# A change to a kernel

A Trainium2 kernel in raw Bass. Each change is traced through the code before it is run; then its result is given, and at the end why.

## The inputs

From the reference program:

~~~python
D_MODEL = 1024
BATCH = 1
SEQ = 512
DEPTH = 1
DEC_BATCH = 1
DEC_SEQ = 512
PAST_LEN = 128
D_MIX = D_MODEL
ATT_HEADS = 8
Q_LORA = 256
KV_LORA = 128
NOPE_DIM = 64
ROPE_DIM = 32
V_DIM = 64
QK_DIM = NOPE_DIM + ROPE_DIM
ATT_WIDTH = ATT_HEADS * V_DIM
HG_HEADS = 4
HG_KEY = 128
HG_VAL = 128
HG_KW = HG_HEADS * HG_KEY
HG_WIDTH = HG_HEADS * HG_VAL
D_FF = 4 * D_MODEL
PLE_DIM = 256
Q_BLOCK = 128
CHUNK = 64
ROPE_THETA = 10000.0
EPS = 1e-6
IN_SIZES = (Q_LORA, KV_LORA, ROPE_DIM, HG_KW, HG_KW, HG_KW, HG_WIDTH, HG_WIDTH)
IN_COLS = sum(IN_SIZES)
IN_SPLITS = tuple(int(s) for s in np.cumsum(IN_SIZES)[:-1])
kernel_name = 'hymba_mla_hgrn2_bidir_encoder'
_drawn_inputs = setup_inputs
def setup_inputs(seed: int = 0) -> dict:
    key = jax.random.key(seed)
    ks = jax.random.split(key, 22)
    f32 = jnp.float32
    def nrm(k, shape, scale):
        return jax.random.normal(k, shape, f32) * scale
    def gain(k, shape):
        return 1.0 + 0.01 * jax.random.normal(k, shape, f32)
    return {
        'x_prompt': nrm(ks[0], (BATCH, SEQ, D_MODEL), 1.0),
        'x_sample': nrm(ks[1], (DEC_BATCH, DEC_SEQ, D_MODEL), 1.0),
        'p_prompt': nrm(ks[2], (DEPTH, BATCH, SEQ, PLE_DIM), 1.0),
        'p_sample': nrm(ks[3], (DEPTH, DEC_BATCH, DEC_SEQ, PLE_DIM), 1.0),
        'norm_mix_pre': gain(ks[4], (DEPTH, D_MODEL)),
        'w_in': nrm(ks[5], (DEPTH, D_MODEL, IN_COLS), D_MODEL ** -0.5),
        'q_norm': gain(ks[6], (DEPTH, Q_LORA)),
        'w_uq': nrm(ks[7], (DEPTH, Q_LORA, ATT_HEADS * QK_DIM), Q_LORA ** -0.5),
        'kv_norm': gain(ks[8], (DEPTH, KV_LORA)),
        'w_ukv': nrm(ks[9], (DEPTH, KV_LORA, ATT_HEADS * (NOPE_DIM + V_DIM)), KV_LORA ** -0.5),
        'att_out_norm': gain(ks[10], (DEPTH, ATT_WIDTH)),
        'hg_lb': nrm(ks[11], (2, DEPTH, HG_KW), 0.5),
        'hg_out_norm': gain(ks[12], (DEPTH, HG_WIDTH)),
        'w_o': nrm(ks[13], (DEPTH, D_MIX, D_MODEL), D_MIX ** -0.5),
        'norm_mix_post': gain(ks[14], (DEPTH, D_MODEL)),
        'norm_mlp_pre': gain(ks[15], (DEPTH, D_MODEL)),
        'w_up': nrm(ks[16], (DEPTH, D_MODEL, D_FF), D_MODEL ** -0.5),
        'w_down': nrm(ks[17], (DEPTH, D_FF, D_MODEL), D_FF ** -0.5),
        'norm_mlp_post': gain(ks[18], (DEPTH, D_MODEL)),
        'w_ple': nrm(ks[19], (DEPTH, PLE_DIM, D_MODEL), PLE_DIM ** -0.5),
        'w_ple_gate': nrm(ks[20], (DEPTH, D_MODEL, D_MODEL), D_MODEL ** -0.5),
        'norm_ple': gain(ks[21], (DEPTH, D_MODEL)),
    }
def setup_inputs(seed=0):
    import zlib
    import numpy as np
    out = dict(_drawn_inputs(seed))
    spreads = {}
    factors = {'norm_mix_pre': 5.705,
     'q_norm': 22.994,
     'kv_norm': 18.524,
     'att_out_norm': 200.0,
     'hg_out_norm': 40.702,
     'norm_mix_post': 38.855,
     'norm_mlp_pre': 139.894,
     'norm_mlp_post': 189.742,
     'norm_ple': 200.0}
    for name, (base, spread) in spreads.items():
        noise = np.random.default_rng([zlib.crc32(name.encode()), seed]).standard_normal(out[name].shape)
        drawn = base * np.exp(spread * noise) if base else spread * noise
        out[name] = __import__('jax').numpy.asarray(drawn.astype(out[name].dtype))
    for name, factor in factors.items():
        out[name] = (out[name] * factor).astype(out[name].dtype)
    return out
~~~

## The kernel

This version passes the check below. Parts that the changes do not touch are left out, as marked.

~~~python
from contextlib import ExitStack
import numpy as np
import concourse.bass as bass
from concourse import mybir
F32 = mybir.dt.float32
F32R = mybir.dt.float32r
I32 = mybir.dt.int32
U8 = mybir.dt.uint8
ALU = mybir.AluOpType
ACT = mybir.ActivationFunctionType
AX = mybir.AxisListType
P = 128
BANK = 512
BANKS = 8
SEQ = 512
T = 1024
TT = T // P
# ... lines 18 to 20 left out
Q_LORA, KV_LORA, ROPE, NOPE, VD = 256, 128, 32, 64, 64
QK = NOPE + ROPE
AH = 8
HH = 4
# ... lines 25 to 27 left out
EPS = 1e-6
CHUNKS = SEQ // P
LEVELS = 7
# ... lines 31 to 37 left out
def trunk_kernel(nc, x, p, norm_mix_pre, w_in, w_uq, w_ukv, att_out_norm, hg_lb, hg_out_norm,
                 w_o, norm_mix_post, norm_mlp_pre, w_up, w_down, norm_mlp_post, w_ple, w_ple_gate, norm_ple,
                 rope_cos, rope_sin, latent_gain, y):
    with ExitStack() as top:
        def sem(ctx, name):
            return ctx.enter_context(nc.semaphore(name))
        def sb(ctx, name, shape, dt=F32, side="left"):
            return ctx.enter_context(nc.sbuf_tensor(name, shape, dt, side=side))
        def row(v):
            return v[0:1, :].to_broadcast([P, v.shape[1]]) if v.shape[0] == 1 else v
        ps = top.enter_context(nc.psum_tensor("ps", [P, BANKS, BANK], F32))
        ident = sb(top, "ident", [P, P])
        ones = sb(top, "ones", [P, P])
        minus_half = sb(top, "minus_half", [P, 32])
# ... lines 52 to 61 left out
        latent = sb(top, "latent", [P, 3, T])
        k_rope = sb(top, "k_rope", [ROPE, T])
        front_at = nc.sbuf_base
        def at(name, shape, dt, offset):
            return nc.alloc_sbuf_tensor_at(name, shape, dt, offset=offset)
# ... lines 67 to 74 left out
        v_att = at("v_att", [P, TT, AH * VD], F32, v_at)
        stat_at = a_at + 65536
        assert stat_at + 2048 <= x_at
        placed, job_dve, job_act, gains_in = (sem(top, n) for n in ("placed", "job_dve", "job_act", "gains_in"))
        JOBS_DVE, JOBS_ACT = 4 + 16 + 4, 16 + 4
# ... lines 80 to 86 stand in the diff
            banks_x = {("v", 0): [0, 1, 2, 3], ("q", 0): [4, 5], ("f", 0): [6, 7], ("b", 0): [0, 1], ("v", 1): [2, 3, 6, 7],
                       ("hg", 0): [2, 3, 0, 1], ("hg", 1): [2, 3, 0, 1], ("rope", 0): [0, 1]}
            for j in range(HH):
# ... lines 90 to 95 stand in the diff
            chunks = [(unit, c) for unit in units for c in range(8 if unit[0] in wide else 4)]
            XTILES, XPAIRS, XAHEAD = len(tiles_x), 3, 2
            SIGMOIDS = [unit for unit in units if unit[0] in ("q", "f", "b", "hg")]
            ended, count = {}, 0
            for unit, c in chunks:
# ... lines 101 to 105 left out
                elif c in (1, 3):
                    for i in range(2 if c == 3 else 1):
                        count += 1
                        ended["bank", unit, i] = count
                    ended["tile", tile_at[unit, c // 2]] = count
            slots = [("kq", 0), ("kq", 1)] + [("lv", l, g) for l in range(LEVELS) for g in range(2)]
# ... lines 112 to 125 stand in the diff
            def columns(unit):
                kind, j = unit
                if kind == "lat":
                    return j * P, P
                if kind == "rope":
                    return 3 * P, ROPE
                if kind in ("q", "f", "b"):
                    return LATENT + "qfb".index(kind) * HH * P + j * P, P
                return LATENT + 3 * HH * P + (kind == "hg") * BANK, BANK
            def weight_x(n):
                unit, c = tiles_x[n]
                base, width = columns(unit)
                if unit[0] in wide:
                    return w_in[c * P:(c + 1) * P, base:base + width]
                return w_in[c * 4 * P:(c + 1) * 4 * P, base:base + width].rearrange("(k p) c -> p k c", p=P)
# ... lines 141 to 143 left out
            scratch_at = h_low_at - 53248
            pair_at = front_at
            wx_high = [at(f"wx_high{i}", [P, BANK], F32R, pair_at_byte + 2048 * i) for i in range(2)]
            wx_low = [at(f"wx_low{i}", [P, BANK], F32R, pair_at_byte + 4096 + 2048 * i) for i in range(2)]
# ... lines 148 to 154 stand in the diff
                for i, n in enumerate(("lb_raw", "lb_exp", "lb_inv", "lb_soft", "lb", "lb_rest")))
            z = at("hg_z", [P, 3, T], F32, total_at_byte + 16384)
            sig = at("sig", [P, 2, BANK], F32, gain_at_byte)
            x_tile = at("x_tile", [P, TT, D], F32, scratch_at)
            xn = at("xn", [P, 2, D], F32, scratch_at + 32768)
            junk = at("junk", [P, D], F32, scratch_at + 40960)
            s_index, t_index, s_xor_t = (at(n, [P, P], I32, scratch_at + 45056 + 512 * i)
                                         for i, n in enumerate(("s_index", "t_index", "s_xor_t")))
            level_of = at("level_of", [P, LEVELS, P], I32, scratch_at + 46592)
            kk = at("kk", [P, 2, 2, SEQ], F32, scratch_at)
            qq = at("qq", [P, 2, 2, SEQ], F32, scratch_at + 8192)
            k_pick = at("k_pick", [P, 2, 2, SEQ], F32, scratch_at + 16384)
            k_sum = at("k_sum", [P, 2, SEQ], F32, scratch_at + 24576)
            totals = at("totals", [P, 2, 2 * SEQ], F32, scratch_at + 28672)
            scores = at("scores", [P, 2, CHUNKS, P], F32, scratch_at + 36864)
# ... lines 170 to 177 stand in the diff
            wkv = at("wkv", [P, 2, AH * VD], F32, scratch_at + 4096)
            q_rope = at("q_rope", [P, 2, T], F32, scratch_at + 8192)
            wq = at("wq", [P, 2, AH * QK], F32, scratch_at + 16384)
            rot = at("rot", [P, T], F32, scratch_at + 22528)
# ... lines 182 to 185 left out
            def halves(buf, g, l, query, chunk=0, chunks=CHUNKS, forward_first=False):
                size = 1 << l
                first, step = (SEQ, size - SEQ) if query else (0, SEQ + size)
                if forward_first:
                    first, step = (size, SEQ - size)
                return bass.AP(buf[:, :, :, :].tensor, g * 2 * SEQ + first + chunk * P,
                               [[part, P], [2 * size, chunks * P // (2 * size)], [step, 2], [1, size]])
            def factors(g, l, query):
                if l == 0:
                    tensor, width, base, dirs = z[:, :, :].tensor, 3 * T, T + g * SEQ, T
                else:
                    tensor, width, base, dirs = totals[:, :, :].tensor, 4 * SEQ, g * 2 * SEQ + total_at(l), SEQ >> l
                first, step = (0, dirs + 1) if query else (1, dirs - 1)
                return bass.AP(tensor, base + first, [[width, P], [2, SEQ >> (l + 1)], [step, 2], [0, 1 << l]])
            loaded = [sem(top, f"x_w_loaded{i}") for i in range(RAW)]
            x_loaded = [sem(top, f"x_loaded{i}") for i in range(TT)]
            (w_high_made, w_low_made, done, gain_loaded, zeroed, consts, indexed, xored, shifted, masked, squared,
             mean_made, rstd_made, xn_made, transposed, high_made, split, lb_loaded, lb_step, sig_made, lat_made,
             v_act, v_dve, z_made, hg_made) = (
                 sem(top, "x_" + n) for n in (
                     "w_high", "w_low", "done", "gain_loaded", "zeroed", "consts", "indexed", "xored", "shifted",
# ... lines 207 to 215 stand in the diff
                 "kt_full", "kt_made", "kv_full", "state_made", "o_full", "o_read", "k_picked"))
            k_decayed = [sem(top, "hg_k_decayed0"), sem(top, "hg_k_decayed1")]
            def sig_index(unit, i):
                return sum(4 if s[0] == "hg" else 2 for s in SIGMOIDS[:SIGMOIDS.index(unit)]) + i
            def sig_taken(engine, n):
                unit = [(s, i) for s in SIGMOIDS for i in range(4 if s[0] == "hg" else 2)][n]
                (kind, j), i = unit
                if kind == "hg":
# ... lines 224 to 226 left out
            def bank_read(pe, unit, i):
                kind, j = unit
                if kind == "v":
                    pe.wait_ge(v_dve if i % 2 else v_act, 2 * j + i // 2 + 1)
                elif kind == "q":
                    pe.wait_ge(z_made, 6 * j + i + 1)
# ... lines 233 to 239 stand in the diff
                    pe.wait_ge(lat_made, 2 * (j + 3 * (kind == "rope")) + i + 1)
            q_scale = float(QK) ** -0.5
# ... lines 242 to 244 left out
            jobs += [("v", i, 0) for i in range(TT)]
# ... lines 246 to 251 left out
            def sp_front(sp):
                def load(n):
# ... lines 254 to 258 left out
                    width = columns(unit)[1]
# ... lines 260 to 264 left out
                sp.dma_start(lgain[:, :], latent_gain).then_inc(lgain_loaded, 16)
# ... lines 266 to 273 left out
                last = HH - 1
                uq = w_uq.rearrange("(k p) (h c) -> p k h c", p=P, h=AH)
                ukv = w_ukv.rearrange("p (h two c) -> p h two c", h=AH, two=2)
                sp.wait_ge(level_full, (last + 1) * 2 * L1)
# ... lines 278 to 282 left out
                sp.wait_ge(kt_full, 4 * (last + 1))
# ... lines 284 to 293 left out
                sp.dma_start(gain[:, 0:HH * HK], row(hg_out_norm)).then_inc(gains_in, 16)
                sp.dma_start(gain[:, HH * HK:], row(att_out_norm)).then_inc(gains_in, 16)
                sp.wait_ge(w_low_made, XTILES)
                sp.wait_ge(k_roped, 1)
                sp.dma_start(k_t4[NOPE:QK, :, :], k_rope[:, :].unsqueeze(1).broadcast_to([ROPE, AH, T])).then_inc(placed, 16)
            def pool_front(pool):
# ... lines 300 to 310 left out
                def root(t):
                    pool.wait_ge(mean_made, t + 1)
                    pool.tensor_tensor(rstd[:, t:t + 1], mean[:, t:t + 1], minus_half[:, 0:1],
                                       ALU.pow).then_inc(rstd_made, 1)
                def keys_of(j, g):
# ... lines 316 to 322 left out
                    pool.tensor_tensor(k_sum[:, g, :], kk[:, g, 0, :], kk[:, g, 1, :],
                                       ALU.add).then_inc(k_sum_made, 1)
# ... lines 325 to 346 left out
                pool.memset(ident[:, :], 0.0).then_inc(zeroed, 1)
                pool.memset(minus_half[:, :], -0.5).then_inc(consts, 1)
# ... lines 349 to 351 left out
                pool.memset(ones[:, :], 1.0).then_inc(consts, 1)
# ... lines 353 to 361 left out
                for t in range(4, TT):
# ... lines 363 to 369 left out
                        totals_of(0, (k - 4) // 2)
                for j in range(HH):
# ... lines 372 to 382 stand in the diff
                            if slot[0] == "o":
                                totals_of(j + 1, slot[1])
# ... lines 385 to 387 left out
            def act_front(act):
# ... lines 389 to 411 left out
                def evict(unit):
                    kind, j = unit
                    for i, bank in enumerate(banks_x[unit]):
# ... lines 415 to 419 left out
                        elif kind in ("lat", "rope"):
                            half = slice(i * BANK, (i + 1) * BANK)
                            out = latent[:, j, half] if kind == "lat" else k_rope[:, half]
                            act.activation(out, ps[0:out.shape[0], bank, :], ACT.Copy).then_inc(lat_made, 1)
                        else:
# ... lines 425 to 427 left out
                            else:
                                act.wait_ge(xn_made, TT)
                            act.activation(sig[:, n % 2, :], ps[:, bank, :], ACT.Sigmoid).then_inc(sig_made, 1)
                def pick_keys(j, l, g):
# ... lines 432 to 434 left out
                        act.wait_ge(k_made, j * 2 + g + 1)
                    if l >= 2:
# ... lines 437 to 442 stand in the diff
                square(1)
                square(2)
# ... lines 445 to 464 left out
                late = [units[unit_at["q", 1] - 1]]
                for j in range(HH):
# ... lines 467 to 477 stand in the diff
                            g = slot[1]
                            for d in range(2):
# ... lines 480 to 482 left out
                        elif slot[0] == "o":
                            g = slot[1]
                            act.wait_ge(o_full, 2 * j + g + 1)
                            act.activation(recur[:, CHUNKS * g:CHUNKS * (g + 1), j, :],
                                           ps[:, 4 + g, :].rearrange("p (c v) -> p c v", c=CHUNKS),
# ... lines 488 to 493 stand in the diff
                                high(tile_at[unit, k if unit[0] in wide else k // 2] + XAHEAD)
                            if k == (7 if unit[0] in wide else 3):
# ... lines 496 to 498 left out
                for n, (kind, m, h) in enumerate(jobs):
                    if kind in "qk":
                        act.wait_ge(job_full, n + 1)
                        out = (q_t if kind == "q" else k_t4)[0:NOPE, 2 * m, HALVES[h]]
                        act.activation(out, ps[0:NOPE, n % BANKS, :], ACT.Copy,
                                       scale=q_scale if kind == "q" else 1.0).then_inc(job_act, 1)
                    elif kind == "v" and m % 2:
                        act.wait_ge(job_full, n + 1)
                        act.activation(v_att[:, m, :], ps[:, n % BANKS, :], ACT.Copy).then_inc(job_act, 1)
            def dve_front(dve):
                def mean_of(t):
                    dve.wait_ge(squared, t + 1)
                    dve.tensor_scalar(mean[:, t:t + 1], ssq[:, t:t + 1], 1.0 / D, EPS, ALU.mult,
                                      ALU.add).then_inc(mean_made, 1)
# ... lines 513 to 525 left out
                def evict(unit):
                    kind, j = unit
                    for i, bank in enumerate(banks_x[unit]):
# ... lines 529 to 539 left out
                        elif kind in ("f", "b"):
# ... lines 541 to 545 left out
                            dve.tensor_scalar(z[:, 1 + d, half], sig[:, n % 2, :], lb_rest[:, col], lb[:, col],
                                              ALU.mult, ALU.add).then_inc(z_made, 1)
                        elif kind == "hg":
                            n = sig_index(unit, i)
                            dve.wait_ge(sig_made, n + 1)
                            if j == 0 and i == 0:
                                dve.wait_ge(k_decayed[1], (HH - 1) * LEVELS + 1)
# ... lines 553 to 589 left out
                def states(j, g):
                    for i in range(3):
                        for d in range(2):
# ... lines 593 to 599 left out
                                dve.wait_ge(total_made, j * (2 * LEVELS) + (g + 1) * LEVELS)
                            col = total_at(LEVELS) + CHUNKS * d + (i if d == 0 else CHUNKS - 1 - i)
                            dve.scalar_tensor_tensor(out=state[:, g, d, i, :], in0=state[:, g, d, i - 1, :],
# ... lines 603 to 619 stand in the diff
                dve.wait_ge(indexed, 2)
                dve.tensor_tensor(s_xor_t[:, :], s_index[:, :], t_index[:, :], ALU.bitwise_xor).then_inc(xored, 1)
                dve.wait_ge(xored, 1)
# ... lines 623 to 635 left out
                dve.tensor_scalar(lb_rest[:, :], lb[:, :], -1.0, 1.0, ALU.mult, ALU.add).then_inc(lb_step, 1)
# ... lines 637 to 665 left out
                for j in range(HH):
                    for slot in slots:
                        if slot == ("kq", 0) and j:
                            queries_of(j, 0)
                            queries_of(j, 1)
                        if slot[0] == "kq":
# ... lines 672 to 682 stand in the diff
                            evict(unit)
                        late = [unit for unit, k in placed_x[j, slot] if k == (7 if unit[0] in wide else 3)]
# ... lines 685 to 688 left out
                for n, (kind, m, h) in enumerate(jobs):
                    bank = ps[:, n % BANKS, :]
                    if kind == "q_rope":
                        dve.wait_ge(job_full, n + 1)
                        dve.wait_ge(o_full, 2 * HH)
                        buf, out = rot[:, HALVES[h]], q_rope[:, m, HALVES[h]]
# ... lines 695 to 705 left out
                        dve.tensor_tensor(out, out, buf, ALU.add).then_inc(q_roped, 1)
                        roped += 1
                        if roped == 4:
                            dve.wait_ge(q_roped, 4)
                            dve.wait_ge(lat_made, 8)
                            kr, kt = k_rope[:, :], rot[0:ROPE, :]
                            dve.stream_shuffle(kt, kr, swap).then_inc(rope_step, 1)
# ... lines 713 to 719 left out
                            dve.tensor_tensor(kr, kr, kt, ALU.add).then_inc(k_roped, 1)
                    elif kind in "qk":
                        dve.wait_ge(job_full, n + 1)
# ... lines 723 to 725 left out
                    elif m % 2 == 0:
                        dve.wait_ge(job_full, n + 1)
                        dve.tensor_copy(v_att[:, m, :], bank).then_inc(job_dve, 1)
            def pe_front(pe):
                last_unit = {}
                def chunk(unit, k):
# ... lines 732 to 749 left out
                    n, width = tile_at[unit, k // 2], columns(unit)[1]
# ... lines 751 to 763 left out
                def free(unit, i):
                    bank = banks_x[unit][i]
                    if bank in last_unit:
                        before, n = last_unit[bank]
                        bank_read(pe, before, n)
                    elif bank >= 4:
                        pe.wait_ge(split, 2 * (TT - 2 + (bank - 4) // 2) + bank % 2 + 1)
                    last_unit[bank] = (unit, i)
                def turn(t):
# ... lines 773 to 775 left out
                    for b in range(2):
                        for k in range(4):
                            last = pe.transpose(ps[:, 4 + 2 * (t % 2) + b, k * P:(k + 1) * P],
                                                xn[:, t % 2, (4 * b + k) * P:(4 * b + k + 1) * P], ident[:, :])
                        last.then_inc(transposed, 1)
                def own(j, g):
# ... lines 782 to 786 left out
                    for ch in range(CHUNKS):
                        cols = slice(g * SEQ + ch * P, g * SEQ + (ch + 1) * P)
                        last = pe.matmul(ps[:, 4 + g, ch * P:(ch + 1) * P], k_sum[:, g, ch * P:(ch + 1) * P],
                                         z[:, 0, cols], start=True, stop=True)
                    last.then_inc(level_full, 1)
                def level(j, l, g):
# ... lines 793 to 798 left out
                    for ch in range(CHUNKS):
                        last = pe.matmul(ps[:, 4 + g, ch * P:(ch + 1) * P], k_pick[:, g, l % 2, ch * P:(ch + 1) * P],
                                         halves(qq, g, l, True, ch, 1), start=True, stop=True)
                    last.then_inc(level_full, 1)
                def keys_turned(j, g):
# ... lines 804 to 811 left out
                    for d in range(2):
                        for i in range(3):
                            ch = i if d == 0 else CHUNKS - 1 - i
                            last = pe.transpose(ps[:, 6 + d, i * P:(i + 1) * P], kk[:, g, d, ch * P:(ch + 1) * P],
                                                ident[:, :])
                        last.then_inc(kt_full, 1)
                def products(j, g):
# ... lines 819 to 823 left out
                    for d in range(2):
                        pe.wait_ge(kt_made, 4 * j + (4 if g else d + 1))
                        for i in range(3):
                            ch = i if d == 0 else CHUNKS - 1 - i
                            last = pe.matmul(ps[:, (6 if g else 4) + d, i * P:(i + 1) * P], k_t[:, g, d, i, :],
                                             hg_vg[:, 0, CHUNKS * g + ch, j * HK:(j + 1) * HK], start=True, stop=True)
                        last.then_inc(kv_full, 1)
                def outputs(j, g):
                    pe.wait_ge(state_made, 12 * j + 6 * g + 6)
                    pe.wait_ge(q_decayed, j * (2 * LEVELS) + 2 * (LEVELS - 1) + g + 1)
                    for ch in range(CHUNKS):
                        out = ps[:, 4 + g, ch * P:(ch + 1) * P]
                        cols = slice(ch * P, (ch + 1) * P)
                        parts = [(qq[:, g, 0, cols], state[:, g, 0, ch - 1, :])] if ch else []
                        parts += [(qq[:, g, 1, cols], state[:, g, 1, 2 - ch, :])] if ch < 3 else []
                        pe.matmul(out, scores[:, g, ch, :], hg_vg[:, 0, CHUNKS * g + ch, j * HK:(j + 1) * HK],
                                  start=True, stop=False)
                        for n, (query, entry) in enumerate(parts):
# ... lines 842 to 858 stand in the diff
                        before, i = last_unit[n]
                        bank_read(pe, before, i)
                    elif n < 6:
                        pe.wait_ge(o_read, 2 * (HH - 1) + n - 4 + 1)
                    elif n < BANKS:
                        pe.wait_ge(state_made, 12 * HH)
# ... lines 865 to 869 left out
                    if kind == "v":
                        return pe.matmul(out, latent[:, 2, m * P:(m + 1) * P], wkv[:, 1, :], start=True, stop=True)
                    if kind == "k":
                        return pe.matmul(out, wkv[:, 0, m * P:(m + 1) * P], latent[:, 2, HALVES[h]], start=True, stop=True)
                    first = m * P + (AH * NOPE if kind == "q_rope" else 0)
                    for k in range(2):
                        last = pe.matmul(out, wq[:, k, first:first + P], latent[:, k, HALVES[h]], start=k == 0, stop=k == 1)
                    return last
# ... lines 878 to 883 left out
                        turn(4 + n)
                step = {"kq": own, "lv": level, "kt": keys_turned, "kv": products, "o": outputs}
# ... lines 886 to 895 stand in the diff
                    product_of(n, kind, m, h).then_inc(job_full, 1)
            return sp_front, act_front, pool_front, dve_front, pe_front
        def back_of():
# ... lines 899 to 907 left out
            first = [sum(depth[seg[0]] for seg in segs[:s]) for s in range(len(segs) + 1)]
# ... lines 909 to 925 left out
            before = {(0, 1): [(0, 4)], (0, 2): [(0, 5)], (0, 3): [(0, 6)], (0, 4): [(0, 7)],
# ... lines 927 to 998 left out
            (s_full, top_made, p_made, pt_full, pt_dve, pt_act, pv_done, inverted, o_read, hg_squared, hg_summed, hg_mean_made,
             hg_rstd_made, hg_scaled, hg_gated, hg_done) = (
                 sem(top, "p5_" + n) for n in (
                     "s_full", "top_made", "p_made", "pt_full", "pt_dve", "pt_act", "pv_done", "inverted", "o_read",
                     "hg_squared", "hg_summed", "hg_mean", "hg_rstd", "hg_scaled", "hg_gated", "hg_done"))
            loaded = [sem(top, f"y_w_loaded{i}") for i in range(RING)]
            (high_made, low_made, done, x_loaded, post_in, pre_in, mlp_in, ple_in, p_in, squared6, mean6_made,
             rstd6_made, scaled6, a_high_made, a_split, squared7, evicted, sum7_made, rstd7_made, added7, squared7x,
             mean7x_made, rstd7x_made, tile7_made, relu_act, relu_dve, hid_high_made, hid_squared, hid_made, summed) = (
                 sem(top, "y_" + n) for n in (
# ... lines 1009 to 1012 left out
            (squared8, mean8_made, rstd8_made, scaled8, added8, p_high_made, p_split, gate_made, product, squared9,
             sum9_made, rstd9_made, scaled9, added9, stored) = (
                 sem(top, "y_" + n) for n in ("squared8", "mean8", "rstd8", "scaled8", "added8", "p_high", "p_split",
# ... lines 1016 to 1043 left out
            def turn(pe, stage, t):
                bank = turn_bank[stage][t] if stage < 3 else t
                if stage == 0:
                    pe.wait_ge(scaled6, t + 1)
                    pe.wait_ge(hg_done, t + 1)
                    if t == 4:
                        pe.wait_ge(o_read, TT)
# ... lines 1051 to 1070 left out
                else:
                    pe.wait_ge(p_in, 16)
                    pe.wait_ge(a_split, 48)
                    for i in range(4):
                        last = pe.transpose(ps[:, bank, i * P:(i + 1) * P],
                                            p_tile[:, 4 * (t % 2) + i, t // 2 * P:(t // 2 + 1) * P], ident[:, :])
                    last.then_inc(done, 1)
                    return
                for part in range(2):
                    for i in range(4):
# ... lines 1081 to 1085 left out
                        last = pe.transpose(ps[:, bank + part, i * P:(i + 1) * P], src, ident[:, :])
                    last.then_inc(done, 1)
            def act_attention(act):
                for s in range(STEPS + 3):
# ... lines 1090 to 1105 left out
                    if h == 2 and t < TT:
                        if t:
                            act.wait_ge(hg_summed, t)
                        act.activation(square_hg[:, :], recur[:, t, :, :].rearrange("p h v -> p (h v)"),
                                       ACT.Square).then_inc(hg_squared, 1)
# ... lines 1111 to 1117 left out
                act.wait_ge(squared6, TT)
                act.wait_ge(hg_summed, TT)
            def norm_square(act, t):
# ... lines 1121 to 1123 left out
                act.activation(square_att[:, :], att_out[:, t, :], ACT.Square, accum_out=ssq6[:, t:t + 1]).then_inc(squared6, 1)
            def pool_attention(pool):
                def norm_root(t):
                    pool.wait_ge(mean6_made, t + 1)
                    pool.tensor_tensor(rstd6[:, t:t + 1], mean6[:, t:t + 1], minus_half[:, 0:1], ALU.pow).then_inc(rstd6_made, 1)
                for t in range(TT):
                    cols = slice(t * HH, (t + 1) * HH)
                    pool.wait_ge(hg_mean_made, t + 1)
                    pool.tensor_tensor(hg_rstd[:, cols], hg_mean[:, cols], minus_half[:, 0:HH], ALU.pow).then_inc(hg_rstd_made, 1)
# ... lines 1133 to 1137 left out
            def dve_attention(dve):
# ... lines 1139 to 1146 left out
                def norm_mean(t):
                    dve.wait_ge(squared6, t + 1)
                    dve.tensor_scalar(mean6[:, t:t + 1], ssq6[:, t:t + 1], 1.0 / HW, EPS, ALU.mult, ALU.add).then_inc(mean6_made, 1)
# ... lines 1150 to 1153 left out
                def hgrn_norm(t, part):
                    tile = recur[:, t, :, :]
                    cols = slice(t * HH, (t + 1) * HH)
                    if part == 0:
                        dve.wait_ge(hg_squared, t + 1)
                        dve.tensor_reduce(hg_ssq[:, cols], square_hg[:, :].rearrange("p (h v) -> p h v", h=HH), AX.X,
                                          ALU.add).then_inc(hg_summed, 1)
                        dve.wait_ge(hg_summed, t + 1)
                        dve.tensor_scalar(hg_mean[:, cols], hg_ssq[:, cols], 1.0 / HK, EPS, ALU.mult,
                                          ALU.add).then_inc(hg_mean_made, 1)
# ... lines 1164 to 1204 left out
            def pe_attention(pe):
# ... lines 1206 to 1208 left out
                for s in range(STEPS + 2):
# ... lines 1210 to 1215 left out
                    if 1 <= s <= STEPS:
# ... lines 1217 to 1220 left out
                        for k in range(QT):
                            last = pe.transpose(ps[:, 2 + r % 2, k * P:(k + 1) * P], prob[:, r % 2, k * P:(k + 1) * P],
                                                ident[:, :])
                        last.then_inc(pt_full, 1)
                    if s >= 2:
# ... lines 1226 to 1230 left out
                        for k in range(QT):
                            last = pe.matmul(ps[:, 4 + tr % 2, hr * VD:(hr + 1) * VD], prob_t[:, r % 2, k, :],
                                             v_att[:, tr // QT * QT + k, hr * VD:(hr + 1) * VD], start=k == 0, stop=k == QT - 1)
                        last.then_inc(pv_done, 1)
                    if h == 3 and 2 <= t < 6:
                        turn(pe, 0, t - 2)
            def sp_tail(sp):
# ... lines 1238 to 1262 left out
                sp.wait_ge(stored, 16 * TT)
            def act_tail(act):
# ... lines 1265 to 1289 left out
                def hid_high_of(s, q, n):
# ... lines 1291 to 1293 left out
                    act.activation(hid_high[:, m, half * BANK:(half + 1) * BANK], relu[:, n % RELUS, :],
                                   ACT.Square).then_inc(hid_high_made, 1)
# ... lines 1296 to 1406 left out
            def pool_tail(pool):
                def root_of(mean_made, mean, rstd, rstd_made, t):
                    pool.wait_ge(mean_made, t + 1)
                    pool.tensor_tensor(rstd[:, t:t + 1], mean[:, t:t + 1], minus_half[:, 0:1],
                                       ALU.pow).then_inc(rstd_made, 1)
# ... lines 1412 to 1431 left out
            def dve_tail(dve):
# ... lines 1433 to 1440 left out
                def sum7_of(t):
                    dve.wait_ge(squared7, 8 * (t // 4) + 4 + t % 4 + 1)
                    dve.scalar_tensor_tensor(out=sum7[:, t:t + 1], in0=ssq7a[:, t:t + 1], scalar=D * EPS,
                                             in1=ssq7b[:, t:t + 1], op0=ALU.add, op1=ALU.add).then_inc(sum7_made, 1)
# ... lines 1445 to 1618 left out
            def pe_tail(pe):
# ... lines 1620 to 1685 left out
                for kind, a, b in steps:
# ... lines 1687 to 1690 left out
                    n, last_k, width = first[a] + b, depth[segs[a][0]] - 1, len(banks_of(a))
# ... lines 1692 to 1761 left out
~~~

## The check

Each version is built for the chip and then run in the instruction-level simulator with its race detector on. The run must end, and the outputs must be finite and agree with the reference within bounds. A version can fail by a data race, a semaphore race, a deadlock, NaN or inf, wrong values, a read of memory that it has not written, or a refusal by the build. The simulator fills memory that was never written with NaN and refuses most reads of bytes that still belong to an earlier tile.

## Change 1, to the kernel above

~~~diff
--- before.py
+++ after.py
@@ -80,7 +80,7 @@
         def front_of():
             units = [("v", 0), ("q", 0), ("f", 0), ("b", 0), ("v", 1)]
             fill = [[("q", 1), ("f", 1), ("b", 1), ("lat", 0)], [("q", 2), ("f", 2), ("b", 2), ("lat", 1)],
-                    [("q", 3), ("f", 3), ("b", 3), ("lat", 2), ("rope", 0)], [("hg", 0), ("hg", 1)]]
+                    [("lat", 2), ("q", 3), ("f", 3), ("b", 3), ("rope", 0)], [("hg", 0), ("hg", 1)]]
             for j in range(HH):
                 units += fill[j]
             unit_at = {unit: u for u, unit in enumerate(units)}
@@ -90,6 +90,7 @@
                 banks_x["lat", j] = [2, 3]
                 if j:
                     banks_x["q", j], banks_x["f", j], banks_x["b", j] = [0, 1], [2, 3], [0, 1]
+            banks_x["lat", 2], banks_x["b", 3] = [0, 1], [2, 3]
             wide = ("v", "hg")
             tiles_x = [(unit, c) for unit in units for c in range(8 if unit[0] in wide else 2)]
             tile_at = {tile: n for n, tile in enumerate(tiles_x)}
@@ -112,14 +113,12 @@
             slots += [("kt", 0), ("kt", 1), ("kv", 0), ("kv", 1), ("o", 0), ("o", 1)]
             after = {("kt", 0): 1, ("kv", 1): 1}
             after.update({slot: 2 for slot in slots if slot[0] == "lv" and slot[2] == 1})
-            more = {("kq", 1): 1, ("kt", 1): 1, ("o", 0): 1, ("o", 1): 1}
-            last_head = {slot: 2 for slot in slots if slot[0] == "lv" and slot[2] == 1 and slot[1]}
-            last_head.update({(kind, g): 1 for kind in ("kt", "kv") for g in range(2)})
+            more = {("kv", 0): 1, ("kt", 1): 1, ("o", 0): 1, ("o", 1): 1}
             first_chunk = chunks.index((fill[0][0], 0))
             placed_x, taken = {}, first_chunk
             for j in range(HH):
                 for slot in slots:
-                    n = (last_head if j == HH - 1 else after).get(slot, 0) + (more.get(slot, 0) if j == 2 else 0)
+                    n = after.get(slot, 0) + (more.get(slot, 0) if j == 2 else 0)
                     placed_x[j, slot] = chunks[taken:taken + n]
                     taken += n
             assert taken == len(chunks)
@@ -148,7 +147,7 @@
             wx_high.append(at("wx_high2", [P, BANK], F32R, pair_at))
             wx_low.append(at("wx_low2", [P, BANK], F32R, pair_at + 2048))
             small_at = pair_at + 4096
-            assert small_at + 512 <= scratch_at
+            assert small_at + 528 <= scratch_at
             ssq, mean, rstd = (at(n, [P, TT], F32, small_at + 32 * i) for i, n in enumerate(("ssq", "mean", "rstd")))
             lb_raw, lb_exp, lb_inv, lb_soft, lb, lb_rest = (
                 at(n, [P, 2 * HH], F32, small_at + 128 + 32 * i)
@@ -170,8 +169,10 @@
             k_t = at("k_t", [P, 2, 2, 3, P], F32, scratch_at + 40960)
             state = at("state", [P, 2, 2, 3, P], F32, scratch_at + 47104)
             latent_sq = at("latent_sq", [P, 3, T], F32, scratch_at + 40960)
-            sum_banks, HALVES = [2, 3, 0, 1], [slice(0, BANK), slice(BANK, 2 * BANK)]
-            l_mean = [latent_sq[:, 2 * m, h * BANK:(h + 1) * BANK] for m in range(2) for h in range(2)]
+            diag = at("diag", [P, 2 * TT, P], F32, scratch_at + 40960)
+            SUM_BANK, SPREAD_BANKS, HALVES = 3, [0, 1], [slice(0, BANK), slice(BANK, 2 * BANK)]
+            l_mean = at("l_mean", [P, 2 * TT], F32, small_at + 400)
+            l_rstd = at("l_rstd", [P, 2 * TT], F32, small_at + 464)
             lgain = at("lgain", [P, 3], F32, small_at + 384)
             cos = at("cos", [P, SEQ], F32, scratch_at)
             sin = at("sin", [P, SEQ], F32, scratch_at + 2048)
@@ -207,9 +208,9 @@
                      "masked", "squared", "mean", "rstd", "xn", "transposed", "high", "split", "lb_loaded", "lb_step",
                      "sig", "lat", "v_act", "v_dve", "z", "hg"))
             (lgain_loaded, latent_squared, sums_full, l_mean_made, l_rstd_made, normed, p4_loaded, rope_step, q_roped, k_roped,
-             job_full) = (sem(top, "p4_" + n) for n in (
+             job_full, q_sq_added, l_mean_first, diag_made, spread_full) = (sem(top, "p4_" + n) for n in (
                  "lgain_loaded", "squared", "sums_full", "mean", "rstd", "normed", "loaded", "rope_step", "q_roped",
-                 "k_roped", "full"))
+                 "k_roped", "full", "q_sq_added", "mean_first", "diag", "spread"))
             (k_made, k_sum_made, total_made, q_made, level_full, level_read, q_decayed, kt_full, kt_made,
              kv_full, state_made, o_full, o_read, k_picked) = (sem(top, "hg_" + n) for n in (
                  "k_made", "k_sum_made", "total_made", "q_made", "level_full", "level_read", "q_decayed",
@@ -233,7 +234,9 @@
                 elif kind in ("f", "b"):
                     pe.wait_ge(sig_made, sig_index(unit, i) + 1)
                 elif kind == "sums":
-                    pe.wait_ge(l_mean_made, i + 1)
+                    pe.wait_ge(l_mean_made, 1)
+                elif kind == "spread":
+                    pe.wait_ge(normed, (2 * i + 2, 5 + i)[j])
                 elif kind == "hg":
                     pe.wait_ge(hg_made, 4 * j + i + 1)
                 else:
@@ -372,11 +375,14 @@
                     for slot in slots:
                         if slot[0] == "lv" and slot[2] == 1:
                             decay_keys(j, slot[1])
-                            if j == HH - 1 and slot[1] in (1, 2):
-                                for n in (2 * slot[1] - 2, 2 * slot[1] - 1):
-                                    pool.wait_ge(l_mean_made, n + 1)
-                                    pool.tensor_tensor(l_mean[n], l_mean[n], minus_half[:, 0:1].broadcast_to([P, BANK]),
-                                                       ALU.pow).then_inc(l_rstd_made, 1)
+                            if j == 2 and slot[1] == 1:
+                                pool.wait_ge(latent_squared, 2)
+                                pool.tensor_tensor(latent_sq[:, 0, :], latent_sq[:, 0, :], latent_sq[:, 1, :],
+                                                   ALU.add).then_inc(q_sq_added, 1)
+                            if j == 2 and slot[1] == 2:
+                                pool.wait_ge(l_mean_made, 1)
+                                pool.tensor_tensor(l_rstd[:, :], l_mean[:, :], minus_half[:, 0:2 * TT],
+                                                   ALU.pow).then_inc(l_rstd_made, 1)
                         if j < HH - 1:
                             if slot[0] == "kt":
                                 keys_of(j + 1, slot[1])
@@ -437,6 +443,9 @@
                         act.wait_ge(level_full, j * (2 * L1) + 2 * (l - 1) + g + 1)
                     act.activation(k_pick[:, g, l % 2, :].rearrange("p (b h t) -> p b h t", h=2, t=1 << l),
                                    halves(kk, g, l, False), ACT.Copy).then_inc(k_picked, 1)
+                def latent_square(m):
+                    act.wait_ge(lat_made, 2 * m + 2)
+                    act.activation(latent_sq[:, m, :], latent[:, m, :], ACT.Square).then_inc(latent_squared, 1)
                 act.wait_ge(lb_step, 1)
                 act.activation(lb_exp[:, :], lb_exp[:, :], ACT.Exp).then_inc(lb_step, 1)
                 square(0)
@@ -467,11 +476,10 @@
                     for slot in slots:
                         if slot[0] == "kq" and j:
                             pick_keys(j, 0, slot[1])
-                            if slot[1] and j == HH - 1:
+                            if slot[1] and j == 2:
                                 act.wait_ge(o_full, 2 * j)
-                                for m in range(3):
-                                    act.wait_ge(lat_made, 2 * m + 2)
-                                    act.activation(latent_sq[:, m, :], latent[:, m, :], ACT.Square).then_inc(latent_squared, 1)
+                                latent_square(0)
+                                latent_square(1)
                         elif slot[0] == "lv" and slot[1] < LEVELS - 1:
                             pick_keys(j, slot[1] + 1, slot[2])
                         elif slot[0] == "kt":
@@ -488,6 +496,8 @@
                                            ACT.Copy).then_inc(o_read, 1)
                         for unit in late:
                             evict(unit)
+                            if unit == ("lat", 2):
+                                latent_square(2)
                         late = []
                         for unit, k in placed_x[j, slot]:
                             if unit[0] in wide or k % 2 == 0:
@@ -603,17 +613,21 @@
                                                      scalar=totals[:, g, col:col + 1], in1=bank, op0=ALU.mult,
                                                      op1=ALU.add).then_inc(state_made, 1)
                 def latent_means():
-                    for n, width in ((0, Q_LORA), (1, Q_LORA), (2, KV_LORA), (3, KV_LORA)):
-                        dve.wait_ge(sums_full, n + 1)
-                        dve.tensor_scalar(l_mean[n], ps[:, sum_banks[n], :], 1.0 / width, EPS, ALU.mult,
-                                          ALU.add).then_inc(l_mean_made, 1)
+                    dve.wait_ge(sums_full, 1)
+                    for n, width in ((0, Q_LORA), (1, KV_LORA)):
+                        dve.tensor_scalar(l_mean[:, n * TT:(n + 1) * TT], ps[:, SUM_BANK, n * TT:(n + 1) * TT], 1.0 / width,
+                                          EPS, ALU.mult, ALU.add).then_inc(l_mean_made if n else l_mean_first, 1)
+                def latent_diag(n):
+                    if n == 0:
+                        dve.wait_ge(l_rstd_made, 1)
+                    dve.tensor_scalar(diag[:, n, :], ident[:, :], l_rstd[:, n:n + 1], None, ALU.mult).then_inc(diag_made, 1)
                 def latent_scaled(m, h):
-                    n = 2 * (m == 2) + h
-                    dve.wait_ge(l_rstd_made, n + 1)
-                    dve.wait_ge(lgain_loaded, 16)
-                    dve.wait_ge(latent_squared, m + 1)
+                    dve.wait_ge(spread_full, 2 * (m == 2) + h + 1)
+                    if m == 0 and h == 0:
+                        dve.wait_ge(lgain_loaded, 16)
+                        dve.wait_ge(latent_squared, 3)
                     dve.scalar_tensor_tensor(out=latent[:, m, HALVES[h]], in0=latent[:, m, HALVES[h]],
-                                             scalar=lgain[:, m:m + 1], in1=l_mean[n], op0=ALU.mult,
+                                             scalar=lgain[:, m:m + 1], in1=ps[:, SPREAD_BANKS[h], :], op0=ALU.mult,
                                              op1=ALU.mult).then_inc(normed, 1)
                 dve.wait_ge(lb_loaded, 16)
                 dve.tensor_tensor(lb_exp[:, :], lb_raw[:, :], lb_raw[:, :], ALU.subtract).then_inc(lb_step, 1)
@@ -672,11 +686,17 @@
                             own_scores(j, slot[1])
                         elif slot[0] == "lv":
                             level(j, slot[1], slot[2])
-                            if j == HH - 1 and slot == ("lv", 1, 0):
+                            if j == 2 and slot == ("lv", 3, 0):
                                 latent_means()
-                            if j == HH - 1 and slot[1] in (4, 5) and slot[2]:
-                                for m, h in ((0, 0), (0, 1), (1, 0)) if slot[1] == 4 else ((1, 1), (2, 0), (2, 1)):
+                            if j == 2 and slot == ("lv", 4, 0):
+                                for n in range(2 * TT):
+                                    latent_diag(n)
+                            if j == 2 and slot == ("lv", 5, 1):
+                                for m, h in ((0, 0), (1, 0), (0, 1), (1, 1)):
                                     latent_scaled(m, h)
+                            if j == 2 and slot == ("lv", 6, 1):
+                                for h in range(2):
+                                    latent_scaled(2, h)
                         elif slot[0] == "kv":
                             states(j, slot[1])
                         for unit in late:
@@ -842,17 +862,25 @@
                             last = pe.matmul(out, query, entry, start=False, stop=n == len(parts) - 1)
                     last.then_inc(o_full, 1)
                 def latent_sums():
-                    for n, parts in ((0, (0, 1)), (1, (0, 1)), (2, (2,)), (3, (2,))):
-                        free_for_sums(n)
-                        pe.wait_ge(latent_squared, max(parts) + 1)
-                        for m in parts:
-                            last = pe.matmul(ps[:, sum_banks[n], :], ones[:, :], latent_sq[:, m, HALVES[n % 2]],
-                                             start=m == parts[0], stop=m == parts[-1])
-                        last.then_inc(sums_full, 1)
-                def free_for_sums(n):
-                    before, i = last_unit[sum_banks[n]]
+                    before, i = last_unit[SUM_BANK]
                     bank_read(pe, before, i)
-                    last_unit[sum_banks[n]] = (("sums", 0), n)
+                    last_unit[SUM_BANK] = (("sums", 0), 0)
+                    pe.wait_ge(q_sq_added, 1)
+                    pe.wait_ge(latent_squared, 3)
+                    for n, m in ((0, 0), (1, 2)):
+                        for t in range(TT):
+                            last = pe.matmul(ps[:, SUM_BANK, n * TT + t:n * TT + t + 1], latent_sq[:, m, t * P:(t + 1) * P],
+                                             ones[:, 0:1], start=True, stop=True)
+                    last.then_inc(sums_full, 1)
+                def latent_spread(n):
+                    for h in range(2):
+                        before, i = last_unit[SPREAD_BANKS[h]]
+                        bank_read(pe, before, i)
+                        last_unit[SPREAD_BANKS[h]] = (("spread", n), h)
+                        first = n * TT + h * 4
+                        pe.wait_ge(diag_made, first + 4)
+                        pe.matmul(ps[:, SPREAD_BANKS[h], :], ones[:, :], diag[:, first:first + 4, :].rearrange("p n t -> p (n t)"),
+                                  start=True, stop=True).then_inc(spread_full, 1)
                 def product_of(n, kind, m, h):
                     out = ps[:, n % BANKS, :]
                     if n < 4:
@@ -886,10 +914,14 @@
                 for j in range(HH):
                     for slot in slots:
                         step[slot[0]](j, *slot[1:])
-                        if j == HH - 1 and slot == ("lv", 0, 1):
+                        if j == 2 and slot == ("lv", 2, 1):
                             latent_sums()
+                        if j == 2 and slot == ("lv", 6, 1):
+                            latent_spread(1)
                         for unit, k in placed_x[j, slot]:
                             chunk(unit, k)
+                        if j == 2 and slot == ("lv", 4, 1):
+                            latent_spread(0)
                 pe.wait_ge(normed, 6)
                 pe.wait_ge(p4_loaded, 16 * 8)
                 for n, (kind, m, h) in enumerate(jobs):
~~~

### Trace

1. Hunks in order.
 - Units: `("lat", 2)` moves to the front of `fill[2]`. `banks_x["lat", 2]` becomes [0, 1] and `banks_x["b", 3]` becomes [2, 3].
 - Placement: `last_head` goes, and `more` uses `("kv", 0)` in place of `("kq", 1)`.
 - Space: the small region grows to 528 bytes. New `diag`, `l_mean` and `l_rstd`; `SUM_BANK` is 3 and `SPREAD_BANKS` is [0, 1].
 - Semaphores: `q_sq_added`, `l_mean_first`, `diag_made`, `spread_full`. `bank_read` gets new `sums` and `spread` cases.
 - Pool: an add and one `pow` in head 2. ACT: squares in head 2.
 - DVE: means, 16 diagonals and six scalings in head 2. PE: sums at `("lv", 2, 1)`, spreads at `("lv", 4, 1)` and `("lv", 6, 1)`.

2. Does `assert taken == len(chunks)` hold? The fills have 16, 16, 20 and 16 chunks, 68 in all. `after` gives 1 + 1 + 7·2 = 16 per head, 64 over four heads, and `more` adds 4. It holds. In head 2 the pairs are: lat2 at lv0 and lv1; q3 at lv2 and lv3; f3 at lv4 and lv5; b3 0,1 at lv6. Then b3 2 is at kt0, b3 3 at kt1, and the rope chunks at kv0, kv1, o0, o1. In head 3, hg0 takes lv0 to lv3 and hg1 takes lv4 to lv6, kt0 and kv1.

3. Space. `lgain` ends at small_at + 396, `l_mean` covers 400..464 and `l_rstd` 464..528, 16 floats each. They do not touch the printed small buffers. The value of `scratch_at - small_at` hangs on left-out lines, so the assert at 528 cannot be totalled.

4. Overlays. Relative to `scratch_at`, `diag` covers 40960..49152. `latent_sq[:, 0:2]` is the same range and `latent_sq[:, 2]` is 49152..53248. `k_t` is 40960..47104 and `state` 47104..53248. Can a square hit head 1's `k_t` or `state`? ACT first runs `act.wait_ge(o_full, 2 * j)`, value 4, so both outputs of heads 0 and 1 are finished. `latent_square(2)` comes later on ACT. Closed.

5. Can `diag` overwrite squares still being read? DVE waits `sums_full` 1, incremented by the last of 16 matmuls; the Trainium skill's tensor engine page says matmuls complete in program order. PE itself had waited `q_sq_added` 1 and `latent_squared` 3, so Pool's read of square 1 is also finished. Then can `k_t` of head 2 overwrite `diag`? The shown PE order puts `latent_spread(1)` at lv 6,1 before `keys_turned(2, 0)`, whose transposes raise `kt_full`. The first waits of the `k_t` copies are left out, but their data comes from those transposes. State writes likewise follow the products. No clash appears.

6. Arithmetic. A sum matmul takes [128 channels, 128 tokens] against `ones[:, 0:1]` and writes one column, token per partition. Group 0 uses the sum of squares 0 and 1 with divisor 256; group 1 uses square 2 with 128. Each column has `start=True, stop=True`, so clearing the bank's bits harms no column already written. `minus_half[:, 0:16]` fits its 32 columns. `diag[p, n, p]` is the rstd of token 128n + p for group 0, and of token 128(n - 8) + p for group 1. `ones` against four diagonals gives out[i, 128t + p] = rstd, N = 512, exactly one bank. The `scalar_tensor_tensor` has just one PSUM tensor input, and Pool touches only SBUF. Legal and equal to the old formula.

7. Bank 3. Its last user before the sums is lat 1, i = 1: wait `lat_made` 4. The next is f3 at lv 4,1, which waits `l_mean_made` 1. Only the second mean raises that; is the first mean's read of bank 3, and its write that Pool reads, covered? The Trainium skill's PSUM page calls the VectorE queue strict FIFO, and its vector page says the next op does not start until the pipe empties, but adds that this is no visibility fence. The two means touch disjoint columns and the semaphore is on the later op, so this is the ordering already assumed by every cumulative DVE count. It closes on that assumption, with a small remainder.

8. Banks 0 and 1: b2, lat2, q3, spread 0, spread 1, rope, hg.
 - q3 waits `lat_made` 5 and 6, from ACT's evict at lv 2,0.
 - Spread 0 waits `z_made` 19 and 20, raised by q3's evict on DVE at lv 4,0.
 - Spread 1 needs `normed` 2 for bank 0 and 4 for bank 1. The DVE order (0,0),(1,0),(0,1),(1,1) makes 2 mean both reads of bank 0 and 4 both of bank 1.
 - Rope waits 5 and 6, the two scalings of m = 2.
 
 Banks 2 and 3: b3 waits f3's sigmoids and hg0 waits b3's. The `diag_made` waits are 4, 8, 12, 16; `spread_full` waits are 1, 1, 2, 2, 3, 4. All match.

9. Deadlock around the means? Pool at lv 1,1 waits `latent_squared` 2, raised in ACT's kq 1 slot. PE at lv 2,1 waits the third square. ACT does that in slot lv 2,0 after `pick_keys(2, 3, 0)`, which needs DVE's `level(2, 2, 0)`. Pool's `decay_keys(2, 2)` stands in its lv 2,1 slot before its wait on `l_mean_made`. DVE makes the means after `level(2, 3, 0)`, whose keys level 3 need only decays 0 to 2. Pool then goes on to decay 3. No cycle.

10. Deadlock around the spreads? DVE makes diagonals at lv 4,0, then evicts q3, whose chunks ended at lv 3,1. PE reaches spread 0 only after its lv 4,1 chunks. DVE takes it at lv 5,1. Spread 1 precedes b3's chunks, and DVE takes it at lv 6,1. No wait points forward.

11. b3 is now evicted in slot kv 0, after Pool's `keys_of(3, 0)` at kt 0, which needs z of b3. Can Pool block what b3 needs? PE's last b3 chunk is at kt 1; its weight tile is prepared two tiles ahead, at f3's second tile (lv 5,1). Whichever engine makes the low half, it precedes kt 0. Rope's first tile is prepared at lv 6,1. DVE's `states(2, 0)` needs `kv_full` and head 2's totals, made in head 1. So DVE reaches the evict, raises `z_made` 23 and 24, and Pool resumes. Rope's second tile, needed at o 0, can follow. Closed as far as printed.

12. Head 3: hg0's first chunk at lv 0,1 needs `lat_made` 8, given by ACT's rope evict at kq 0. Its DVE evict at lv 4,0 needs `k_decayed[1]` 22, from decay 0. hg1 at lv 4,1 needs `hg_made` 1..4, just made. It ends at kv 1 and is evicted at o 0.

13. `lgain_loaded` is now awaited a head earlier. Its DMA is shown ahead of lines 266 to 273; whether the rolling weight loads precede it is left out. The latent scalings wait `latent_squared` 3, so no square still reads `latent`. The products wait `normed` 6.

14. Weighing: every printed wait value, bank handoff and overlay closes. The riskiest new access is `diag` over the squares and `k_t`, closed by `dve.wait_ge(sums_full, 1)` and by PE order before `kt_full`. What remains is unseen: the 528-byte assert, left-out waits in the z evicts and key builds, and the lone semaphore on two means. The forecast is a pass.

Verdict before the run: it passes the check (chance of passing: 82 in 100).

### Result

The version was refused by the build.

~~~text
AssertionError: SBUF tensor l_mean_88 offset=109072 not aligned to 32
  line 1791, in kernel: trunk_kernel(nc, *args, y)
  line 1734, in trunk_kernel: sp_front, act_front, pool_front, dve_front, pe_front = front_of()
  line 174, in front_of: l_mean = at("l_mean", [P, 2 * TT], F32, small_at + 400)
  line 66, in at: return nc.alloc_sbuf_tensor_at(name, shape, dt, offset=offset)
~~~

## Trying a fix

The build refuses `l_mean` because its byte offset, 109072, is not a multiple of 32. The change places it at `small_at + 400`, so `small_at` is 108672, which is 32 · 3396; the 400 leaves a remainder of 16. `l_rstd` at `small_at + 464` has the same remainder and would be refused next. Step 3 of the trace compared only the ranges and never the starts. `lgain` starts at 384 and ends at 396, so the next legal start is 416. The repair tried here supplies aligned starts for both 64-byte buffers: 416..480 and 480..544. The space assert must follow to 544. Moving them up keeps them clear of every printed small buffer, and `diag` at `scratch_at + 40960` shares the start of `k_t`, so it is aligned already.

~~~diff
--- before.py
+++ after.py
@@ -148,5 +148,5 @@
             wx_low.append(at("wx_low2", [P, BANK], F32R, pair_at + 2048))
             small_at = pair_at + 4096
-            assert small_at + 528 <= scratch_at
+            assert small_at + 544 <= scratch_at
             ssq, mean, rstd = (at(n, [P, TT], F32, small_at + 32 * i) for i, n in enumerate(("ssq", "mean", "rstd")))
             lb_raw, lb_exp, lb_inv, lb_soft, lb, lb_rest = (
@@ -172,6 +172,6 @@
             diag = at("diag", [P, 2 * TT, P], F32, scratch_at + 40960)
             SUM_BANK, SPREAD_BANKS, HALVES = 3, [0, 1], [slice(0, BANK), slice(BANK, 2 * BANK)]
-            l_mean = at("l_mean", [P, 2 * TT], F32, small_at + 400)
-            l_rstd = at("l_rstd", [P, 2 * TT], F32, small_at + 464)
+            l_mean = at("l_mean", [P, 2 * TT], F32, small_at + 416)
+            l_rstd = at("l_rstd", [P, 2 * TT], F32, small_at + 480)
             lgain = at("lgain", [P, 3], F32, small_at + 384)
             cos = at("cos", [P, SEQ], F32, scratch_at)
~~~

Both starts become multiples of 32 and the buffers stay disjoint. The total should fit: the build had passed the assert at 528, and `x_tile` had been accepted at `scratch_at`, so `scratch_at` and `small_at` are both multiples of 32 and their gap is at least 544. The refusal came before any simulation, so a fault in the moved units, in left-out waits or in the lone semaphore on two means could still show. That is the main risk. Chance of passing: 77 in 100.

The patched version passed the check.

The run confirms that the starts at 416 and 480 are accepted and that the rest of the change passes; the patched version was not run on a chip. The patch cures the fault for the check, adds no order and gives up only 16 bytes of the small region. The raised assert was not tested alone. By the printed lines one buffer could instead take 320 to 384, unless a left-out line uses it.

## Why change 1 failed

The builder's message sets the deciding rule: an SBUF tensor placed by a call like the one here, `nc.alloc_sbuf_tensor_at(name, shape, dt, offset=offset)`, must start on a multiple of 32 bytes. The Trainium skill's SBUF page asks only that an operand start at a multiple of its element size, which the refused F32 tensor does, so the placement rule is the stricter one. Before the change both kinds of mean lay inside `latent_sq`, as slices that needed no placement of their own.

On a chip. The build refuses this version, so no program exists and nothing reaches a chip.

The trace in hindsight. Step 3 went wrong. It tested overlap and left the upper bound open, as if any free byte range were a legal place for a tensor, and never tested the start. Step 6's "Legal and equal to the old formula" rested on engines, memories and shapes, and did not cover the placement.

The printed code gave the hint. `ssq`, `mean` and `rstd` sit at `small_at + 32 * i`, the six `lb` tensors at `small_at + 128 + 32 * i`, and `lgain`, only 12 bytes long, at 384. All of these stand on a grid of 32 bytes from `small_at`, and the two new tensors left it.

Step 14's forecast of a pass was false, and its list of what remained left out the start offsets. It counted the 528-byte assert as an open risk; the build passed it. Its other open points, the left-out waits and the lone semaphore on two means, raised no fault when the patched version ran.

To carry over. When a change adds SBUF tensors at hand-computed offsets, divide each start offset by the builder's 32-byte placement unit as well as checking overlap and the end of the region. Neighbours whose starts all fall on multiples of 32 hint at that unit, though only weakly where, as with `ssq` and the `lb` tensors, each one is exactly 32 bytes long.
